# A change to a kernel

A Trainium2 kernel in raw Bass. Each change is traced through the code before it is run; then its result is given, and at the end why.

## The inputs

From the reference program:

~~~python
D_MODEL = 1024
BATCH = 1
SEQ = 256
DEPTH = 2
EPS = 1e-6
A_GROUPS = 4
A_GROUP_DIM = 128
A_CHUNK = 128
A_WIDTH = A_GROUPS * A_GROUP_DIM
B_WINDOWS = (2, 4, 8, 16)
B_GROUPS = 4
B_GROUP_DIM = 128
B_WIDTH = B_GROUPS * B_GROUP_DIM
C_HEADS = 8
C_HEAD = 64
C_WIDTH = C_HEADS * C_HEAD
C_DECAY_LORA = 64
C_AAA_LORA = 64
C_GATE_LORA = 128
C_LORA = C_DECAY_LORA + C_AAA_LORA + C_GATE_LORA
C_PROJ = 3 * C_WIDTH + C_LORA
C_GN_EPS = 64e-5
D_HEADS = 8
D_HEAD = 64
D_WIDTH = D_HEADS * D_HEAD
D_GROUPS = 2
D_STATE = 128
D_CONV = 4
D_CHUNK = 128
D_CONV_DIM = D_WIDTH + 2 * D_GROUPS * D_STATE
N_BRANCH = 4
BRANCH_WIDTH = 512
IN_SPLITS = (2 * A_WIDTH, B_WIDTH, C_PROJ, D_WIDTH, D_CONV_DIM, D_HEADS, N_BRANCH * D_MODEL)
IN_DIM = sum(IN_SPLITS)
D_FF = 3584
N_EXPERTS = 8
TOP_K = 2
N_DENSE = (DEPTH + 1) // 2
N_MOE = DEPTH // 2
kernel_name = 'hybrid_gated_4mixer_moe_trunk'
F32 = jnp.float32
~~~

The reference program's inputs, by name, type and shape:

~~~text
x: float32 [1, 256, 1024]
norm_mix_g: float32 [2, 1024]
w_in: float32 [2, 1024, 8968]
a_ln_g: float32 [2, 512]
a_ln_b: float32 [2, 512]
a_w_s: float32 [2, 4, 128, 128]
a_b_s: float32 [2, 4, 128]
b_w_pool: float32 [2, 4, 128, 128]
b_scale: float32 [2, 512]
c_mix: float32 [2, 1792]
c_w0: float32 [2, 512]
c_w2: float32 [2, 64, 512]
c_a0: float32 [2, 512]
c_a2: float32 [2, 64, 512]
c_g2: float32 [2, 128, 512]
c_k_k: float32 [2, 512]
c_k_a: float32 [2, 512]
c_r_k: float32 [2, 8, 64]
c_ln_g: float32 [2, 512]
c_ln_b: float32 [2, 512]
d_conv_w: float32 [2, 4, 1024]
d_conv_b: float32 [2, 1024]
d_dt_bias: float32 [2, 8]
d_a_log: float32 [2, 8]
d_skip: float32 [2, 8]
d_norm_g: float32 [2, 512]
w_branch: float32 [2, 4, 512, 1024]
w_out: float32 [2, 1024, 1024]
norm_ffn_g: float32 [2, 1024]
ffn_w_gate: float32 [1, 1024, 3584]
ffn_w_up: float32 [1, 1024, 3584]
ffn_w_down: float32 [1, 3584, 1024]
moe_router: float32 [1, 1024, 8]
moe_w_gate: float32 [1, 8, 1024, 3584]
moe_w_up: float32 [1, 8, 1024, 3584]
moe_w_down: float32 [1, 8, 3584, 1024]
norm_final_g: float32 [1024]
~~~

## The kernel

This version passes the check below. Parts that the changes do not touch are left out, as marked.

~~~python
from contextlib import ExitStack
import concourse.bass as bass
from concourse import mybir
F32 = mybir.dt.float32
F32R = mybir.dt.float32r
ALU = mybir.AluOpType
ACT = mybir.ActivationFunctionType
AX_X = mybir.AxisListType.X
P = 128
T = 256
D = 1024
DT = D // P
L = 2
# ... lines 14 to 17 left out
H = 8
HEADS = [0, 2, 4, 6, 1, 3, 5, 7]
S_ORDER = [0, 4, 1, 5, 2, 6, 3, 7]
CT = 14
# ... lines 22 to 28 left out
FLOOR = 1e-24
# ... lines 30 to 67 left out
CC_LIST = [("ones", T), ("eps", 1), ("gn_eps", 1), ("ident", P), ("heads", P), ("strict_up", P), ("incl_up", P), ("low2", P), ("up2", P),
           ("off", LEVELS * P), ("slots", CAP), ("slot", 1), ("count", 4 * T), ("reset", 4 * T), ("sel", H * P)]
EARLY = 16
CC, _n = {}, 0
for _name, _k in CC_LIST:
    CC[_name] = _n
    _n += _k
NCC = _n
N_KEPT = CC["count"]
# ... lines 77 to 83 left out
NREP = 3 * 512
M_USES = ([("norm1", 0), ("dt", 1), ("cb", 2), ("xt0", 3), ("xt1", 0), ("bt", 1), ("dtT", 2)]
          + [(f"row{i}", (3 + i) % 4) for i in range(4)]
          + [("st", 3), ("yd0", 0), ("yd1", 1), ("a0", 2), ("a1", 3), ("dn", 0), ("b0", 1), ("b1", 2)]
          + [("cw0", 3), ("cw1", 0), ("ca0", 1), ("ca1", 2), ("cg0", 3), ("cg1", 0), ("ss", 1),
# ... lines 89 to 102 left out
M_USES += [("mu0", 2), ("mu1", 3), ("va", 0), ("vr0", 1), ("vr1", 2)]
# ... lines 104 to 110 left out
def bank_plan(uses):
    total, plan = [0] * 4, {}
    for stage, bank in uses:
        total[bank] += 1
        assert stage not in plan
        plan[stage] = (bank, total[bank])
# ... lines 117 to 124 left out
def trunk(nc, x_in, stream, pp_in, cc_in, sw_in, rep_in, out):
    with ExitStack() as ctx:
        def sb(name, shape):
            return ctx.enter_context(nc.sbuf_tensor(name, shape, F32))
        def sem(name):
            return ctx.enter_context(nc.semaphore(name))
        x = sb("x", [P, DT, T])
        h_at = -(-nc.sbuf_base // 32) * 32
        h = sb("h", [P, DT, T])
        h_high = ctx.enter_context(nc.sbuf_tensor("h_high", [P, DT, T], F32R))
        ring_at = -(-nc.sbuf_base // 32) * 32
# ... lines 136 to 142 stand in the diff
        rstd = sb("rstd", [P, T])
        rms = sb("rms", [P, T])
        small = sb("small", [P, 256])
        arena_at = -(-nc.sbuf_base // 32) * 32
        arena = sb("arena", [P, 31336])
# ... lines 148 to 154 left out
        def tiles(at, n, w=T):
            return area(at, n * w).rearrange("p (n t) -> p n t", n=n)
        def const(name, n=P):
            return cc[:, CC[name]:CC[name] + n]
        def par(l, name, j=0, rows=P):
            return pp[0:rows, l, PP[name] + j:PP[name] + j + 1]
        def block_half(ap, v, odd):
            return ap.rearrange("p s (m two b) -> p s m two b", two=2, b=2 << v)[:, :, :, odd, :]
        def in_block(v, rows=slice(0, P)):
            at = CC["off"] + (v - 1) % LEVELS * P
            return cc[rows, at:at + 64]
        def over(ap, n):
            return ap.unsqueeze(1).to_broadcast([ap.shape[0], n, ap.shape[1]])
        def along(ap, w):
            return ap.unsqueeze(2).to_broadcast([ap.shape[0], ap.shape[1], w])
        ident, ones, heads = const("ident"), const("ones"), const("heads")
# ... lines 171 to 176 left out
        zc = tiles(4096, CT, T + 1)
# ... lines 178 to 187 left out
        ahead = small[:, 120:122]
# ... lines 189 to 215 left out
        gg = tiles(11816, 4)
        oo = tiles(6144, 4)
        kept = small[:, 128:128 + L * CT].rearrange("p (l j) -> p l j", l=L)
        w_log, c_sum, aa, kk = (tiles(20072 + i * 1024, 4) for i in range(4))
# ... lines 220 to 226 stand in the diff
        mg = [tiles(12840, 2), tiles(13352, 2), h[:, 4:6, :], h[:, 6:8, :]]
        mg_low = [part("mg_low0", 12840, [2, T]), part("mg_low1", 13352, [2, T])]
        mg_low += [nc.alloc_sbuf_tensor_at(f"mg_low{i}", [P, 2, T], F32R, offset=h_at + 4 * 512 * i) for i in (2, 3)]
        mg_high = part("mg_high", 15976, [DT, T])
# ... lines 231 to 261 left out
        tok_scale, tok_rms, slot_scale = small[:, 44:46], small[:, 46:48], small[0:CAP, 48:50]
        restart = small[:, 64:80]
        comb_tok = small[:, 82:100].rearrange("p (c e) -> p c e", c=NCH)
        place_tok = small[:, 100:118].rearrange("p (c e) -> p c e", c=NCH)
# ... lines 266 to 288 left out
        v_seq = sem("v_seq")
# ... lines 290 to 292 left out
        S = {n: sem(n) for n in (
# ... lines 294 to 296 left out
            "cum_ready e_ready kr_ready krsq ss_ready ss_sqrt rk_ready ab_ready x_ready "
            "s0_ready cent osq yc_ready gated b_done logits_top probs comb_ready xg_ready scale_ready chosen_ready htok_high_ready htok_low_ready slot_ready back_turned y_low_out rows_in rows_ready rows_turned crow_filled h_again "
           "zg_scaled gu_scaled out_ready counted htok_done flag_ready put_ready back_ready "
            "later_ready sc_later_ready by_head_ready spread_ready sr_ready vr_ready reset_ready y_high_ready y_low_ready mg_high_ready mg_low_ready y_half hg_filled weights_filled hg_high_ready hg_ready silu_tok hid_ready hid_turned eu_high_ready eu_ready y_ready zeroed back_filled back_drained h_split h_split_high gu_part").split()}
# ... lines 301 to 304 left out
        def m_free(eng, l, stage):
            bank, n = M_PLAN[stage]
            if l * M_TOTAL[bank] + n > 1:
                eng.wait_ge(m_drained[bank], l * M_TOTAL[bank] + n - 1)
# ... lines 309 to 318 left out
        def mb(stage):
            return mbank[M_PLAN[stage][0]]
# ... lines 321 to 353 left out
        class Count:
            def __init__(self, eng, own):
                self.eng, self.own, self.n = eng, own, {}
            def add(self, ins, s):
                ins.then_inc(s, 1)
                self.n[id(s)] = self.n.get(id(s), 0) + 1
            def step(self, ins, s=None):
                s = s or self.own
                self.add(ins, s)
                self.eng.wait_ge(s, self.n[id(s)])
        block = ctx.enter_context(nc.Block())
        @block.sync
        def _(sp):
            first = CC["ident"]
            sp.dma_start(cc[:, 0:first], cc_in[:, 0:first]).then_inc(consts_in, 16)
# ... lines 369 to 371 left out
            for s in range(RING):
                sp.dma_start(ring[:, s, :], stream[s]).then_inc(landed[s], 16)
                if s == 1:
                    sp.dma_start(sw[:, :], sw_in[0]).then_inc(layer_sw_in, 16)
                    sp.dma_start(cc[:, first:N_KEPT], cc_in[:, first:N_KEPT]).then_inc(all_consts_in, 16)
                    counts = cc_in[:, CC["count"]:CC["count"] + 4 * T].rearrange("p (g t) -> p g t", g=4)
                    sp.dma_start(early[:, :, :], counts[:, :, 0:EARLY]).then_inc(all_consts_in, 16)
                    sp.dma_start(rep[:, :], rep_in[0]).then_inc(layer_in, 16)
# ... lines 380 to 396 left out
        def _(pe):
            pe.wait_ge(consts_in, 16)
            def mm(o, a, b, start=True, stop=True):
                return pe.matmul(o, a, b, start=start, stop=stop, skip_group_check=True)
# ... lines 401 to 407 left out
            def fill(l, stage, last):
                last.then_inc(m_filled[M_PLAN[stage][0]], 1)
            def feature_sum(l, stage, mat, src, n, scale=1):
                m_free(pe, l, stage)
                for j in range(n):
                    last = mm(mb(stage)[:, 0:T], mat, src[:, j, :], j == 0, j == n - 1)
                fill(l, stage, last)
            def two_banks(l, name, lhs, rhs):
                for i in range(2):
                    m_free(pe, l, f"{name}{i}")
                    for j in (2 * i, 2 * i + 1):
                        last = mm(mb(f"{name}{i}")[:, (j % 2) * T:(j % 2 + 1) * T], lhs(j), rhs(j))
                    fill(l, f"{name}{i}", last)
# ... lines 421 to 430 stand in the diff
                    last = pe.transpose(mb(stage)[:, i * P:(i + 1) * P], src, ident)
                fill(l, stage, last)
            def step_rows(l):
                pe.wait_ge(layer_sw_in, 16 * (l + 1))
                m_free(pe, l, "dt")
# ... lines 436 to 439 left out
                fill(l, "dt", last)
            def project(l, lo, hi):
                for n in range(lo, hi):
# ... lines 443 to 456 left out
                    if name == "v":
# ... lines 458 to 462 left out
                        for c in range(NCH):
                            for k in range(4):
                                tc = slice(c * P, (c + 1) * P)
# ... lines 466 to 487 left out
            def mixer_d_rows(l):
                pe.wait_ge(S["conv_silu"], l + 1)
                m_free(pe, l, "cb")
# ... lines 491 to 495 left out
                fill(l, "cb", last)
# ... lines 497 to 500 left out
                m_free(pe, l, "dtT")
                for i, src in enumerate((d_dt, d_cs)):
                    for c in range(NCH):
                        last = pe.transpose(mb("dtT")[:, (2 * i + c) * H:(2 * i + c + 1) * H], src[:, c * P:(c + 1) * P],
                                            ident[0:H, 0:H])
                fill(l, "dtT", last)
                for i in range(4):
                    m_free(pe, l, f"row{i}")
                    for j in range(2):
                        hd = 2 * i + j
                        last = mm(mb(f"row{i}")[:, j * T:(j + 1) * T], ident[0:H, hd:hd + 1].to_broadcast([H, P]), d_cs)
                    fill(l, f"row{i}", last)
# ... lines 513 to 522 left out
            def mixer_d_states(l):
                m_done(pe, l, "bt")
                pe.wait_ge(S["xde_ready"], l + 1)
                m_free(pe, l, "st")
                for g in range(2):
                    last = mm(mb("st")[:, g * T:(g + 1) * T], btok[:, g, :], xde[:, g * T:(g + 1) * T])
                fill(l, "st", last)
            def mixer_d_out(l, c):
                pe.wait_ge(S["mt_ready"], 2 * (NCH * l + c + 1))
                m_free(pe, l, f"yd{c}")
# ... lines 533 to 541 left out
                fill(l, f"yd{c}", last)
# ... lines 543 to 546 left out
            def mixer_a(l):
                pe.wait_ge(S["wm_ready"], l + 1)
                for c in range(NCH):
                    pe.wait_ge(S["vn_ready"], NCH * l + c + 1)
                    m_free(pe, l, f"a{c}")
# ... lines 552 to 554 left out
                    fill(l, f"a{c}", last)
            def mixer_b(l):
                pe.wait_ge(S["pooled"], l + 1)
                two_banks(l, "b", lambda j: sw[:, SW["pool"] + j * P:SW["pool"] + (j + 1) * P], lambda j: yB[:, j, :])
            def mixer_c(l):
                def side(point):
                    merge_quarters(l, *SIDE_AT[point])
                side("cw")
# ... lines 563 to 570 stand in the diff
                pe.wait_ge(S["by_head_ready"], 1)
                head_sums(l, "ss", tmp1)
                side("bo")
                pe.wait_ge(S["rk_ready"], l + 1)
                two_banks(l, "bo", lambda j: heads, lambda j: tmp2[:, j, :])
                for c in range(NCH):
                    turn(l, f"vt{c}", [zc[:, 8 + j, 1 + c * P:1 + (c + 1) * P] for j in range(4)])
                side("sr")
                pe.wait_ge(S["spread_ready"], l + 1)
                pe.wait_ge(S["sr_ready"], l + 1)
# ... lines 581 to 585 left out
                for c in range(NCH):
                    tc = slice(c * P, (c + 1) * P)
                    half = lambda hd: slice(64 * (hd % 2), 64 * (hd % 2) + 64)
                    for q in range(2):
                        m_free(pe, l, f"n{q}{c}")
                    for i in range(4):
                        for q in range(2):
                            hd = HEADS[4 * q + i]
                            last = mm(mb(f"n{q}{c}")[:, i * P:(i + 1) * P], ar[half(hd), hd // 2, c, 0, :], nb[half(hd), hd // 2, tc])
                            if i == 3:
                                fill(l, f"n{q}{c}", last)
                    for p in range(4):
                        two = S_ORDER[2 * p:2 * p + 2]
                        for slot in two:
                            m_free(pe, l, f"s{slot}{c}")
                        for i, src in enumerate((nb, ka)):
                            for slot in two:
                                hd, st_ = HEADS[slot], f"s{slot}{c}"
                                both = ar[half(hd), hd // 2, c, :, :].rearrange("p a t -> p (a t)")
                                last = mm(mb(st_)[:, i * T:(i + 1) * T], src[half(hd), hd // 2, tc], both)
                                if i:
                                    fill(l, st_, last)
                        if p:
                            side(f"s{p}{c}")
                    for v in range(LEVELS - 1):
# ... lines 611 to 618 left out
                        m_free(pe, l, f"t{v}{c}")
# ... lines 620 to 624 left out
                        fill(l, f"t{v}{c}", last)
                        pe.wait_ge(S["later_ready"], level)
                        m_free(pe, l, f"z{v}{c}")
                        for i in range(4):
                            last = pe.transpose(mb(f"z{v}{c}")[:, i * P:(i + 1) * P], later[:, 2 * i:2 * i + 2, :].rearrange("p s b -> p (s b)"), ident)
                        fill(l, f"z{v}{c}", last)
# ... lines 631 to 633 left out
                        for g in range(2):
                            m_free(pe, l, f"x{g}{v}{c}")
                        for i in range(4):
                            for g in range(2):
                                rows = slice(64 * g, 64 * g + 64)
                                last = mm(mb(f"x{g}{v}{c}")[:, i * 64:(i + 1) * 64], zz[rows, i, :], tp[rows, i, :])
                                if i == 3:
                                    fill(l, f"x{g}{v}{c}", last)
# ... lines 642 to 723 left out
                head_sums(l, "va", tiles(7696, 4))
                side("vr")
                pe.wait_ge(S["vr_ready"], l + 1)
# ... lines 727 to 908 left out
            def gather(pair, first=False):
# ... lines 910 to 918 left out
                for i in range(0, 4, some):
                    for src in (htok_high, htok_low):
                        if first:
                            pe.wait_ge(S["htok_high_ready"], i + 2)
                            pe.wait_ge(S["htok_low_ready"], 1 if i == 0 and src is htok_high else i + 2)
# ... lines 924 to 1092 left out
        def _(act):
# ... lines 1094 to 1097 left out
            gn_eps = cc[:, CC["gn_eps"]:CC["gn_eps"] + 1]
            def drain(l, stage, ins):
                q.add(ins, m_drained[M_PLAN[stage][0]])
            def norm(x_done, stage_filled, root, sq=sq, total=mbank[0]):
                A(small[:, 63:64], eps, ACT.Sqrt).then_inc(a_seq, 1)
# ... lines 1103 to 1108 left out
            def evacuate(l, units):
                for unit in units:
                    name, i = unit
                    act.wait_ge(chunks_used, unit_chunk(l, unit) + 1)
                    src = gb(unit)[:, :]
# ... lines 1114 to 1127 left out
                    else:
                        act.wait_ge(S["kept_ready"], 1)
                        for j in range(2):
                            q.add(A(zc[:, 2 * i + j, 1:T + 1], two[:, j, :], ACT.Copy, scale=kept[:, l, 2 * i + j:2 * i + j + 1]), S["zc_kept"])
                        continue
                    q.add(ins, g_drained[G_PLAN[unit][0]])
            def mixer_d_dt(l):
                act.wait_ge(S["dt_raw"], l + 1)
                q.step(A(d_abs, d_raw, ACT.Abs))
                q.step(A(d_abs, d_abs, ACT.Exp, scale=-1.0))
                q.step(A(ahead[0:H, 0:1], par(l, "a_log", rows=H), ACT.Exp))
                q.step(A(d_ln, d_abs, ACT.Ln, bias=1.0), S["dt_exp"])
            def mixer_d(l):
# ... lines 1141 to 1145 left out
                drain(l, "bt", A(btok[:, :, :], mb("bt")[:, 0:T].rearrange("p (g n) -> p g n", g=2), ACT.Copy))
                q.step(A(small[:, 63:64], eps, ACT.Exp))
# ... lines 1148 to 1155 left out
                drain(l, "st", A(st[:, :, :], mb("st")[:, :].rearrange("p (g n) -> p g n", g=2), ACT.Copy))
# ... lines 1157 to 1163 left out
                drain(l, "dn", A(rms[:, :], mb("dn")[:, 0:T], ACT.Sqrt, scale=1.0 / 512, bias=eps))
            def mixer_a(l):
                act.wait_ge(S["v_stats"], l + 1)
                q.add(A(small[:, 16:18], small[:, 16:18], ACT.Sqrt, bias=eps), S["v_std"])
            def mixer_b(l):
                for i in range(2):
                    filled(act, l, f"b{i}")
                    for j in range(2):
                        ins = A(yB[:, 2 * i + j, :], mb(f"b{i}")[:, j * T:(j + 1) * T], ACT.Copy, scale=par(l, "b_scale", 2 * i + j))
                        (q.add(ins, a_seq) if j == 0 else drain(l, f"b{i}", ins))
            def mixer_c(l):
# ... lines 1175 to 1179 left out
                q.add(A(zc[0:64, 12, 1:T + 1], zc[0:64, 12, 1:T + 1], ACT.Tanh), S["lora_ready"])
                q.add(A(zc[:, 13, 1:T + 1], zc[:, 13, 1:T + 1], ACT.Sigmoid), S["lora_ready"])
                side("cw")
                act.wait_ge(S["kr_ready"], l + 1)
                q.add(A(tmp1[:, :, :], kk[:, :, :], ACT.Square), S["krsq"])
                for name, dst, bias in (("cw", w_log, "w0"), ("ca", aa, "a0")):
                    for i in range(2):
                        filled(act, l, f"{name}{i}")
                        for j in range(2):
                            ins = A(dst[:, 2 * i + j, :], mb(f"{name}{i}")[:, j * T:(j + 1) * T], ACT.Sigmoid,
                                    bias=par(l, bias, 2 * i + j))
                            (q.add(ins, a_seq) if j == 0 else drain(l, f"{name}{i}", ins))
                for i in range(2):
                    filled(act, l, f"cg{i}")
                    drain(l, f"cg{i}", A(gg[:, 2 * i:2 * i + 2, :], mb(f"cg{i}")[:, :].rearrange("p (j t) -> p j t", j=2), ACT.Copy))
                act.wait_ge(S["cum_ready"], l + 1)
                q.add(A(e_in[:, :, :], c_sum[:, :, :], ACT.Exp), S["e_ready"])
                q.add(A(e_neg[:, :, :], c_sum[:, :, :], ACT.Exp, scale=-1.0), S["e_ready"])
                q.add(A(e_ex[:, :, :], w_log[:, :, :], ACT.Exp), S["e_ready"])
                q.add(A(small[:, 28:32], small[:, 28:32], ACT.Exp), S["e_ready"])
# ... lines 1200 to 1206 stand in the diff
                    drain(l, f"vt{c}", A(cv[:, c, :], mb(f"vt{c}")[:, :], ACT.Copy))
                side("sr")
                z_highs(l, SIDE_AT["kt"][0] // 2 + N_SLOTS)
                for i, name in enumerate(("kt", "nt")):
                    filled(act, l, name)
                    drain(l, name, A(kbt[:, i, :], mb(name)[:, :], ACT.Copy))
                side("kt")
                for c in range(NCH):
                    side(f"s1{c}", f"s3{c}")
                    for v in range(LEVELS):
# ... lines 1217 to 1228 left out
                        for g, st_ in enumerate((f"z{v}{c}", f"y{v}{c}") if v == LEVELS - 1 else (f"z{v}{c}",)):
                            filled(act, l, st_)
                            drain(l, st_, A(zz[:, 4 * g:4 * g + 4, :], mb(st_)[:, :].rearrange("p (i t) -> p i t", i=4), ACT.Copy))
# ... lines 1232 to 1241 left out
                    for i in range(2):
                        drain(l, f"W{i}{c}", A(wb[:, i * T:(i + 1) * T], mb(f"W{i}{c}")[:, 0:T], ACT.Copy))
                    side(f"U{c}")
                    filled(act, l, f"U{c}")
                    drain(l, f"U{c}", A(ub, mb(f"U{c}")[:, :], ACT.Copy))
                    side(f"O{c}")
                    filled(act, l, f"O{c}")
                    drain(l, f"O{c}", A(oo[:, :, c * P:(c + 1) * P], mb(f"O{c}")[:, :].rearrange("p (j t) -> p j t", j=4), ACT.Copy))
                side("mu")
                act.wait_ge(S["cent"], 2 * (l + 1))
# ... lines 1252 to 1258 stand in the diff
                    n = highs[0] - 2 * l * N_LATE
                    m, b = n // 2, n % 2
                    c = chunk0(l) + NZ + m
                    act.wait_ge(landed[c % RING], 16 * (c // RING + 1))
# ... lines 1263 to 1266 left out
            def y_split(l, branch):
                for i in range(2):
                    if branch == 2:
                        act.wait_ge(S["yc_ready"], 2 * l + i + 1)
                    two = slice(2 * i, 2 * i + 2)
                    A(y_high[:, two, :], (yA, yB, yC, yD)[branch][:, two, :], ACT.Copy).then_inc(S["y_high_ready"], 1)
            def gates(l, lo, hi):
                for q4 in range(lo, hi):
# ... lines 1275 to 1286 left out
                    if (step, i) == (2, 0):
                        m_done(act, l, "b0")
                        m_done(act, l, "b1")
                        act.wait_ge(a_seq, q.n[id(a_seq)])
# ... lines 1291 to 1386 left out
            for l in range(L):
                norm(lambda i: act.wait_ge(ffn_drained, FT + i + 1) if l else act.wait_ge(x_loaded[i], 16), lambda: filled(act, l, "norm1"),
                     lambda ins: drain(l, "norm1", ins))
# ... lines 1390 to 1417 left out
                if l == 0:
                    act.dma_start(rep[:, :], rep_in[1]).then_inc(layer_in, 16)
                    act.wait_ge(chunks_used, unit_chunk(l, ("pj", 7, 0)) + 1)
                    high(1)
                if l == 0:
                    norm(lambda i: g_done(act, l, ("out", i)), lambda: filled(act, l, "norm2"), lambda ins: drain(l, "norm2", ins))
                    split_h(1)
                    dense()
                else:
# ... lines 1427 to 1434 left out
                    drain(l, "norm2", A(tok_rms, mbank[0][:, 0:2 * E:E], ACT.Sqrt, scale=1.0 / D, bias=eps))
                    act.wait_ge(S["scale_ready"], 1)
                    for i in range(2):
                        for c in range(NCH):
                            act.wait_ge(S["htok_done"], 2 * i + c + 1)
                            A(htok_high[:, c, i * 512:(i + 1) * 512], gbank[2 * i + c][:, :], ACT.Copy,
                              scale=tok_scale[:, c:c + 1]).then_inc(S["htok_high_ready"], 1)
# ... lines 1442 to 1492 left out
        def _(dve):
# ... lines 1494 to 1501 left out
            def drain(stage, ins):
                q.add(ins, m_drained[M_PLAN[stage][0]])
# ... lines 1504 to 1507 left out
            def scale(dst, bank, done):
# ... lines 1509 to 1518 left out
            def mixer_d_dt(l):
                filled(dve, l, "dt")
                drain("dt", V.tensor_scalar(d_raw, mb("dt")[0:H, 0:T], par(l, "dt_bias", rows=H), None, ALU.add))
# ... lines 1522 to 1531 left out
            def mixer_d_conv(l):
                for i in range(4):
                    g_done(dve, l, ("xbc", i))
                for k in range(4):
                    z_low(l, 8 + k)
                    for j in range(8):
# ... lines 1538 to 1540 left out
                        else:
                            ins = V.scalar_tensor_tensor(conv[:, j, :], xbc[:, j, k:k + T], w, conv[:, j, :], ALU.mult, ALU.add)
# ... lines 1543 to 1548 left out
            def mix(l, i):
                unit = ("c", i)
                dve.wait_ge(S["zc_kept"], CT * l + 2 * i + 2)
                for j in range(2):
                    z = zc[:, 2 * i + j, 2:T + 1]
                    ins = V.scalar_tensor_tensor(z, gb(unit)[:, j * T:(j + 1) * T - 1], par(l, "mix", 2 * i + j), z, ALU.mult, ALU.add)
                    q.add(ins, g_drained[G_PLAN[unit][0]] if j else v_seq)
            def mixer_d(l):
# ... lines 1557 to 1559 left out
                drain("cb", TT(cbm[:, :, :], mb("cb")[:, :].rearrange("p (i t) -> p i t", i=4), over(up, 4), ALU.mult))
                filled(dve, l, "dtT")
                drain("dtT", V.tensor_copy(area(17256, 32), mb("dtT")[:, 0:32]))
                m_done(dve, l, "dtT")
                for c in range(NCH):
                    filled(dve, l, f"xt{c}")
                    drain(f"xt{c}", TT(xd[:, c, :].rearrange("p (h d) -> p h d", h=H),
                                       mb(f"xt{c}")[:, :].rearrange("p (h d) -> p h d", h=H), along(tok[:, 0, c, :], 64), ALU.mult))
                for i in range(4):
# ... lines 1569 to 1575 left out
                    drain(f"row{i}", TT(d_end[:, 2 * i:2 * i + 2].unsqueeze(2), row[:, :, P - 1:P], tok[:, 1, 0, 2 * i:2 * i + 2].unsqueeze(2),
# ... lines 1577 to 1587 left out
                q.step(TT(xde.rearrange("p (h d) -> p h d", h=H), xd[:, 0, :].rearrange("p (h d) -> p h d", h=H), along(d_end, 64), ALU.mult),
# ... lines 1589 to 1604 left out
                for c in range(NCH):
# ... lines 1606 to 1608 left out
                    for j in range(4):
                        ins = V.scalar_tensor_tensor(yD[:, j, c * P:(c + 1) * P], conv[:, j, c * P:(c + 1) * P], par(l, "skip", j),
                                                     mb(f"yd{c}")[:, j * P:(j + 1) * P], ALU.mult, ALU.add)
                        (q.add(ins, v_seq) if j < 3 else drain(f"yd{c}", ins))
                m_done(dve, l, "yd1")
                m_done(dve, l, "yd0")
                dve.wait_ge(v_seq, q.n[id(v_seq)])
# ... lines 1616 to 1621 left out
                q.step(V.reciprocal(rstd[:, :], rms[:, :]))
                for j in range(4):
                    ins = V.scalar_tensor_tensor(yD[:, j, :], yD[:, j, :], par(l, "norm_d", j), rstd[:, :], ALU.mult, ALU.mult)
                    (q.add(ins, v_seq) if j == 0 else q.add(ins, S["yd_ready"]))
                dve.wait_ge(S["yd_ready"], q.n[id(S["yd_ready"])])
            def mixer_a(l):
# ... lines 1628 to 1631 left out
                for c in range(NCH):
                    g_done(dve, l, ("v", c))
                    q.step(V.bn_stats(small[:, 6 * c:6 * c + 6], vtok[:, c, :]))
                    q.step(V.bn_aggr(small[:, 12 + 20 * c:14 + 20 * c], small[:, 6 * c:6 * c + 6]))
                    q.step(V.tensor_copy(small[:, 16 + c:17 + c], small[:, 13 + 20 * c:14 + 20 * c]), S["v_stats"] if c else None)
                dve.wait_ge(S["v_std"], l + 1)
                q.step(V.reciprocal(small[:, 16:18], small[:, 16:18]))
                for c in range(NCH):
                    v = vtok[:, c, :]
                    q.step(V.tensor_scalar(v, v, small[:, 12 + 20 * c:13 + 20 * c], small[:, 16 + c:17 + c], ALU.subtract, ALU.mult))
                    q.step(TT(v, v, rep[:, 0:512], ALU.mult))
                    q.step(TT(v, v, rep[:, 512:1024], ALU.add), S["vn_ready"])
            def mixer_a_out(l):
                for i in range(2):
                    g_done(dve, l, ("u", i))
                for c in range(NCH):
                    filled(dve, l, f"a{c}")
                    y = yA[:, :, c * P:(c + 1) * P]
                    drain(f"a{c}", TT(y, mb(f"a{c}")[:, :].rearrange("p (g t) -> p g t", g=4),
                                      rep[:, 1024:1536].rearrange("p (g t) -> p g t", g=4), ALU.add))
                    m_done(dve, l, f"a{c}")
                    q.step(TT(y, y, u[:, :, c * P:(c + 1) * P], ALU.mult), S["ya_ready"])
            def mixer_c(l):
                def side(first, last=None):
                    products(l, SIDE_AT[first][0], SIDE_AT[last or first][1])
                z_lows(l, N_SLOTS)
                mix(l, 6)
# ... lines 1659 to 1665 stand in the diff
                r, k, v = zc[:, 0:4, 1:T + 1], zc[:, 4:8, 1:T + 1], zc[:, 8:12, 1:T + 1]
                for j in range(4):
                    ins = V.tensor_scalar(kk[:, j, :], k[:, j, :], par(l, "k_k", j), None, ALU.mult)
                    (q.add(ins, v_seq) if j < 3 else q.step(ins, S["kr_ready"]))
                dve.wait_ge(v_seq, q.n[id(v_seq)])
                z_lows(l, 6)
                side("cw")
# ... lines 1673 to 1679 left out
                mid = small[:, 20:28]
                q.step(V.tensor_scalar(mid.unsqueeze(2), by_chunk(c_sum)[:, :, P - 1:P], 0.5, None, ALU.mult))
                q.step(TT(by_chunk(c_sum), by_chunk(c_sum), along(mid, P), ALU.subtract))
                q.step(TT(small[:, 28:32], small[:, 20:28:2], small[:, 21:28:2], ALU.add))
# ... lines 1684 to 1686 left out
                m_done(dve, l, "ca1")
                for j in range(4):
                    q.add(V.tensor_scalar(k2[:, j, :], aa[:, j, :], -1.0, par(l, "k_a", j), ALU.add, ALU.mult), v_seq)
                dve.wait_ge(v_seq, q.n[id(v_seq)])
                for j in range(4):
# ... lines 1692 to 1698 stand in the diff
                    if j < 3:
                        q.add(ins, v_seq)
                    else:
                        q.step(ins, S["rk_ready"])
                dve.wait_ge(v_seq, q.n[id(v_seq)])
                side("ss", "bo")
# ... lines 1705 to 1711 stand in the diff
                    drain(f"bo{i}", TT(bv[:, 2 * i:2 * i + 2, :], mb(f"bo{i}")[:, :].rearrange("p (j t) -> p j t", j=2),
                                       v[:, 2 * i:2 * i + 2, :], ALU.mult))
                arj = ar.rearrange("p j c a t -> p (j c) a t")
                rc = r.rearrange("p j (c t) -> p j c t", c=NCH)
                q.add(TT(ar[:, :, :, 1, :], rc, e_in.rearrange("p j (c t) -> p j c t", c=NCH), ALU.mult), v_seq)
                z_lows(l, 12)
                for i in range(2):
                    filled(dve, l, f"sr{i}")
                    drain(f"sr{i}", TT(kk[:, 2 * i:2 * i + 2, :], mb(f"sr{i}")[:, :].rearrange("p (j t) -> p j t", j=2),
# ... lines 1721 to 1723 left out
                q.add(TT(arj[:, :, 0, :], by_chunk(kk), by_chunk(e_ex), ALU.mult), v_seq)
# ... lines 1725 to 1728 left out
                mask = cc[:, CC["strict_up"]:CC["strict_up"] + 2 * P]
                for c in range(NCH):
                    for g in range(2):
                        four = slice(4 * g, 4 * g + 4)
# ... lines 1733 to 1735 left out
                        drain(f"n{g}{c}", TT(xx[:, four, :], mb(f"n{g}{c}")[:, :].rearrange("p (i t) -> p i t", i=4), over(const("low2"), 4), ALU.mult))
                    for n, slot in enumerate(S_ORDER):
                        if n == 4:
                            for g in range(2):
                                four = slice(4 * g, 4 * g + 4)
                                m_done(dve, l, f"n{g}{c}")
                                q.step(TT(xx[:, four, :], xx[:, four, :], over(ident, 4), ALU.add), S["x_ready"])
                        st_ = f"s{slot}{c}"
                        filled(dve, l, st_)
                        drain(st_, TT(sc[:, slot, :, :].rearrange("p (b a) t -> p b (a t)", b=2), mb(st_)[:, :].rearrange("p (b f) -> p b f", b=2), over(mask, 2), ALU.mult))
                    z_lows(l, SIDE_AT[f"s3{c}"][1] // 2 + 2)
                    side(f"s1{c}", f"s3{c}")
                    for lv in range(LEVELS):
                        z_lows(l, SIDE_AT[f"z{lv}{c}"][1] // 2 + 3)
                        filled(dve, l, f"t{lv}{c}")
                        if lv < LEVELS - 1:
                            drain(f"t{lv}{c}", TT(tp[:, :, :], mb(f"t{lv}{c}")[:, 0:T].rearrange("p (i t) -> p i t", i=4),
                                                  over(in_block(lv), 4), ALU.mult))
                        else:
                            drain(f"t{lv}{c}", V.tensor_copy(tt[64:P, :, 0:64], mb(f"t{lv}{c}")[64:P, :].rearrange("p (i t) -> p i t", i=H)))
# ... lines 1756 to 1759 left out
                        if lv < LEVELS - 1:
                            for g in range(2):
# ... lines 1762 to 1767 left out
                                drain(f"x{g}{lv}{c}", TT(to, mb(f"x{g}{lv}{c}")[:, 0:T].rearrange("p (s m b) -> p s m b", s=4, b=2 << lv), to, ALU.add))
                        else:
# ... lines 1770 to 1772 left out
                            drain(f"x{lv}{c}", V.tensor_copy(zz[0:64, :, 64:P], mb(f"x{lv}{c}")[0:64, :].rearrange("p (i t) -> p i t", i=H)))
# ... lines 1774 to 1776 left out
                    if c == 0:
                        filled(dve, l, "S")
                        drain("S", TT(s0[:, :, :], mb("S")[:, 0:256].rearrange("p (j f) -> p j f", j=4), along(small[:, 28:32], 64), ALU.mult))
# ... lines 1780 to 1787 left out
                for i in range(2):
                    o2 = oo[:, 2 * i:2 * i + 2, :].rearrange("p j t -> p (j t)")
                    drain(f"mu{i}", V.scalar_tensor_tensor(o2, mb(f"mu{i}")[:, :], -1.0 / 64, o2, ALU.mult, ALU.add))
                    m_done(dve, l, f"mu{i}")
                    q.add(marker(), S["cent"])
# ... lines 1793 to 1799 stand in the diff
                    filled(dve, l, f"vr{i}")
                    drain(f"vr{i}", TT(oo[:, 2 * i:2 * i + 2, :], mb(f"vr{i}")[:, :].rearrange("p (j t) -> p j t", j=2),
                                       oo[:, 2 * i:2 * i + 2, :], ALU.mult))
                for i in range(2):
                    m_done(dve, l, f"vr{i}")
                for j in range(4):
                    q.add(V.tensor_scalar(oo[:, j, :], oo[:, j, :], par(l, "ln_g", j), par(l, "ln_b", j), ALU.mult, ALU.add), v_seq)
                dve.wait_ge(v_seq, q.n[id(v_seq)])
# ... lines 1808 to 1812 left out
                for i in range(2):
                    two = slice(2 * i, 2 * i + 2)
# ... lines 1815 to 1825 left out
            def y_lows(l, branch):
                for i in range(2):
                    dve.wait_ge(S["y_high_ready"], 2 * (4 * l + MERGE_ORDER.index(branch)) + i + 1)
                    two = slice(2 * i, 2 * i + 2)
# ... lines 1830 to 1997 left out
            def router():
# ... lines 1999 to 2001 left out
                q.add(V.memset(small[:, 82:118], 0.0), v_seq)
# ... lines 2003 to 2008 left out
                v1, v2, dd = small[:, 32:34], small[:, 34:36], small[:, 36:38]
                p1, p2_ = small[:, 40:42], small[:, 42:44]
                logits = mbank[1][:, 0:16].rearrange("p (c e) -> p c e", c=NCH)
                def pick(lg, top, first):
                    q.step(V.tensor_reduce(top, lg, AX_X, ALU.max))
                    q.step(TT(r3(4), lg, along(top, E), ALU.is_equal))
# ... lines 2015 to 2018 left out
                q.step(V.reciprocal(tok_scale, tok_rms), S["scale_ready"])
# ... lines 2020 to 2027 left out
                q.add(V.tensor_reduce(small[:, 80:81], mbank[1][:, 32:40], AX_X, ALU.max), v_seq)
# ... lines 2029 to 2032 left out
                dve.wait_ge(v_seq, q.n[id(v_seq)])
                q.step(V.tensor_scalar(small[:, 80:81], small[:, 80:81], CAP + 0.5, None, ALU.is_gt))
                q.step(V.tensor_copy(flag[:, 0:1], small[:, 80:81]), S["flag_ready"])
                dve.wait_ge(S["probs"], 1)
                q.add(TT(r3(4), r3(1), along(p1, E), ALU.mult), v_seq)
                q.step(TT(r3(5), r3(2), along(p2_, E), ALU.mult))
                q.step(TT(comb_tok[:, :, 0:E], r3(4), r3(5), ALU.add), S["comb_ready"])
                V.memset(back.bitcast(F32), 0.0).then_inc(S["back_ready"], 1)
            def htok_lows(i, c):
                dve.wait_ge(S["htok_high_ready"], 2 * i + c + 1)
                two = slice(i * 512, (i + 1) * 512)
                V.scalar_tensor_tensor(htok_low[:, c, two], gbank[2 * i + c][:, :], tok_scale[:, c:c + 1], htok_high[:, c, two],
                                       ALU.mult, ALU.subtract).then_inc(S["htok_low_ready"], 1)
            def again():
                own = Count(dve, S["rows_ready"])
                for c in range(NCH):
                    own.step(V.tensor_scalar(rstd[:, c * P:(c + 1) * P], ident, tok_scale[:, c:c + 1], None, ALU.mult))
# ... lines 2050 to 2058 left out
            for l in range(L):
# ... lines 2060 to 2065 left out
                for i in range(4):
                    split_h(2 * l, i)
                dve.wait_ge(chunks_used, chunk0(l) + 1)
                scale(zg[:, 0:2, :], gb(("zg", 0)), S["zg_scaled"])
                for n in range(2, 8):
# ... lines 2071 to 2080 stand in the diff
                        q.step(TT(in_block(0, rows), square("low2"), square("up2"), ALU.add))
                        q.step(TT(in_block(0, rows), in_block(0, rows), square("ident"), ALU.add))
                        for lv in range(1, LEVELS - 1):
                            q.step(TT(in_block(lv, rows), in_block(lv - 1, rows), square("off", lv - 1), ALU.add))
                    q.step(V.tensor_scalar(kept[:, :, :], pp[:, :, PP["mix"]:PP["mix"] + CT], -1.0, 1.0, ALU.mult, ALU.add), S["kept_ready"])
# ... lines 2086 to 2099 left out
            def last_norm(n):
                dve.wait_ge(m_drained[0], L * M_TOTAL[0] + 1 + n)
                q.step(V.reciprocal(rstd[:, :], rms[:, :]))
                for k in range(DT):
                    q.add(V.scalar_tensor_tensor(h[:, k, :], x[:, k, :], par(0, "norm_final", k), rstd[:, :], ALU.mult, ALU.mult), S["out_ready"])
# ... lines 2105 to 2116 left out
def kernel(x, norm_mix_g, w_in, a_ln_g, a_ln_b, a_w_s, a_b_s, b_w_pool, b_scale, c_mix, c_w0, c_w2, c_a0, c_a2, c_g2,
# ... lines 2118 to 2164 left out
    rep = np.zeros((L, P, NREP), np.float32)
# ... lines 2166 to 2186 left out
    cc = np.zeros((P, NCC), np.float32)
# ... lines 2188 to 2201 left out
~~~

## The check

Each version is built for the chip and then run in the instruction-level simulator with its race detector on. The run must end, and the outputs must be finite and agree with the reference within bounds. A version can fail by a data race, a semaphore race, a deadlock, NaN or inf, wrong values, a read of memory that it has not written, or a refusal by the build. The simulator fills memory that was never written with NaN and refuses most reads of bytes that still belong to an earlier tile.

## Change 1, to the kernel above

~~~diff
--- before.py
+++ after.py
@@ -136,7 +136,7 @@
         ring = sb("ring", [P, RING, CW])
         cc = sb("cc", [P, N_KEPT])
         early = sb("early", [P, 4, EARLY])
-        by_head = sb("by_head", [P, 4, H])
+        by_head = sb("by_head", [P, 32])
         pp = sb("pp", [P, L, NPP])
         sw = sb("sw", [P, NSW])
         rep = sb("rep", [P, NREP])
@@ -220,7 +220,7 @@
         e_in, e_neg, e_ex = (tiles(7696 + i * 1024, 4) for i in range(3))
         k2 = tiles(10792, 4)
         reset = area(8720, 1024)
-        spread = rep[0:H, 1024:1536]
+        spread = rep[:, 1024:1024 + 2 * P]
         tmp1 = tiles(18024, 4)
         tmp2 = tiles(19048, 4)
         sg = rep[:, 0:1024].rearrange("p (b f) -> p b f", b=2)
@@ -421,10 +421,16 @@
             def head_sums(l, stage, src):
                 m_free(pe, l, stage)
                 for j in range(4):
-                    last = mm(mb(stage)[0:H, 0:T], by_head[:, j, :], src[:, j, :], j == 0, j == 3)
+                    last = mm(mb(stage)[32 * j:32 * j + 32, 0:T], by_head[:, :], src[:, j, :])
                 fill(l, stage, last)
             def over_heads(l, name):
-                two_banks(l, name, lambda j: spread[:, j * P:(j + 1) * P], lambda j: rstd[0:H, :])
+                for i in range(2):
+                    m_free(pe, l, f"{name}{i}")
+                for j in (0, 2, 1, 3):
+                    rows = slice(64 * (j // 2), 64 * (j // 2) + 64)
+                    last = mm(mb(f"{name}{j // 2}")[:, (j % 2) * T:(j % 2 + 1) * T], spread[rows, (j % 2) * P:(j % 2 + 1) * P], rstd[rows, :])
+                    if j % 2:
+                        fill(l, f"{name}{j // 2}", last)
             def turn(l, stage, parts):
                 m_free(pe, l, stage)
                 for i, src in enumerate(parts):
@@ -563,8 +569,17 @@
                 pe.wait_ge(S["lora_ready"], 2 * (l + 1))
                 w2 = sw[0:64, SW["w2a2"]:SW["w2a2"] + 512]
                 a2 = sw[64:P, SW["w2a2"]:SW["w2a2"] + 512]
-                two_banks(l, "cw", lambda j: w2[:, j * P:(j + 1) * P], lambda j: zc[0:64, 12, 1:T + 1])
-                two_banks(l, "ca", lambda j: a2[:, j * P:(j + 1) * P], lambda j: zc[64:P, 12, 1:T + 1])
+                for i in range(2):
+                    m_free(pe, l, f"cw{i}")
+                    m_free(pe, l, f"ca{i}")
+                    for j in range(2):
+                        tc, mc = slice(j * T, (j + 1) * T), slice((2 * i + j) * P, (2 * i + j + 1) * P)
+                        last = mm(mb(f"cw{i}")[:, tc], w2[:, mc], zc[0:64, 12, 1:T + 1])
+                        if j:
+                            fill(l, f"cw{i}", last)
+                        last = mm(mb(f"ca{i}")[:, tc], a2[:, mc], zc[64:P, 12, 1:T + 1])
+                        if j:
+                            fill(l, f"ca{i}", last)
                 two_banks(l, "cg", lambda j: sw[:, SW["g2"] + j * P:SW["g2"] + (j + 1) * P], lambda j: zc[:, 13, 1:T + 1])
                 side("ss")
                 pe.wait_ge(S["krsq"], l + 1)
@@ -1200,7 +1215,7 @@
                 side("ss")
                 filled(act, l, "ss")
                 m_done(act, l, "ss")
-                q.add(A(rstd[0:H, :], rstd[0:H, :], ACT.Sqrt), S["ss_sqrt"])
+                q.add(A(rstd[:, :], rstd[:, :], ACT.Sqrt), S["ss_sqrt"])
                 side("bo")
                 for c in range(NCH):
                     filled(act, l, f"vt{c}")
@@ -1252,7 +1267,7 @@
                 q.add(A(tiles(7696, 4)[:, :, :], oo[:, :, :], ACT.Square), S["osq"])
                 side("va")
                 filled(act, l, "va")
-                drain(l, "va", A(rstd[0:H, :], mb("va")[0:H, 0:T], ACT.Sqrt, scale=1.0 / 64, bias=gn_eps[0:H]))
+                drain(l, "va", A(rstd[:, :], mb("va")[:, 0:T], ACT.Sqrt, scale=1.0 / 64, bias=gn_eps))
                 side("vr")
             def z_highs(l, upto):
                 while highs[0] < 2 * l * N_LATE + min(upto, 2 * N_LATE):
@@ -1659,7 +1674,10 @@
                 y_lows(l, 0)
                 for c in range(NCH):
                     m_done(dve, l, f"a{c}")
-                q.step(V.tensor_copy(spread.rearrange("p (h m) -> p h m", h=H), along(ident[0:H, 0:H], 64)), S["spread_ready"])
+                for o in range(2):
+                    q.add(V.tensor_reduce(small[:, 54 + 2 * o:56 + 2 * o], ident.rearrange("p (h q) -> p q h", q=64)[:, 32 * o:32 * o + 2, :], AX_X, ALU.add), v_seq)
+                dve.wait_ge(v_seq, q.n[id(v_seq)])
+                q.step(V.tensor_copy(spread.rearrange("p (a m) -> p a m", a=4), along(small[:, 54:58], 64)), S["spread_ready"])
                 for i in range(CT // 2):
                     g_done(dve, l, ("c", i))
                 dve.wait_ge(S["pooled"], l + 1)
@@ -1692,7 +1710,7 @@
                     q.add(V.scalar_tensor_tensor(k2[:, j, :], k2[:, j, :], 1.0, k[:, j, :], ALU.add, ALU.mult), v_seq)
                 dve.wait_ge(v_seq, q.n[id(v_seq)])
                 filled(dve, l, "ss")
-                drain("ss", V.tensor_scalar(rstd[0:H, :], mb("ss")[0:H, 0:T], FLOOR, None, ALU.max))
+                drain("ss", V.tensor_scalar(rstd[:, :], mb("ss")[:, 0:T], FLOOR, None, ALU.max))
                 z_lows(l, 9)
                 for j in range(4):
                     ins = V.scalar_tensor_tensor(tmp2[:, j, :], r[:, j, :], par(l, "r_k", j), k2[:, j, :], ALU.mult, ALU.mult)
@@ -1705,7 +1723,7 @@
                 dve.wait_ge(S["e_ready"], 4 * (l + 1))
                 q.step(TT(ka[:, :, :], k2[:, :, :], e_neg[:, :, :], ALU.mult))
                 dve.wait_ge(S["ss_sqrt"], l + 1)
-                q.step(V.reciprocal(rstd[0:H, :], rstd[0:H, :]), S["sr_ready"])
+                q.step(V.reciprocal(rstd[:, :], rstd[:, :]), S["sr_ready"])
                 z_lows(l, 11)
                 for i in range(2):
                     filled(dve, l, f"bo{i}")
@@ -1793,7 +1811,7 @@
                 z_lows(l, SIDE_AT["va"][1] // 2 + 2)
                 side("mu", "va")
                 m_done(dve, l, "va")
-                q.step(V.reciprocal(rstd[0:H, :], rstd[0:H, :]), S["vr_ready"])
+                q.step(V.reciprocal(rstd[:, :], rstd[:, :]), S["vr_ready"])
                 side("vr")
                 z_lows(l, SIDE_END // 2 + 3)
                 for i in range(2):
@@ -2071,10 +2089,8 @@
                     z_low(l, n)
                 dve.wait_ge(all_consts_in, 32)
                 if l == 0:
-                    q.step(V.memset(by_head[:, :, :], 0.0))
-                    for j in range(4):
-                        ins = V.tensor_copy(by_head[:, j, 2 * j:2 * j + 2], cc[:, CC["heads"]:CC["heads"] + P:64])
-                        (q.step(ins, S["by_head_ready"]) if j == 3 else q.add(ins, v_seq))
+                    q.step(V.memset(by_head[:, :], 0.0))
+                    q.step(V.tensor_copy(by_head[:, 0:2], cc[:, CC["heads"]:CC["heads"] + P:64]), S["by_head_ready"])
                     for g in range(2):
                         rows, at = slice(64 * g, 64 * g + 64), 64 * g
                         square = lambda name, lv=0: cc[rows, CC[name] + lv * P + at:CC[name] + lv * P + at + 64]
~~~

### Trace

1. Hunks in order.
 - `by_head` becomes `[P, 32]` instead of `[P, 4, H]`.
 - `spread` becomes `rep[:, 1024:1280]` instead of `rep[0:8, 1024:1536]`.
 - `head_sums` writes four 32-partition strips of one bank; `over_heads` contracts 64 rows and alternates two banks.
 - `cw` and `ca` are interleaved on PE, banks 3/0 and 1/2.
 - ACT `Sqrt` for `ss` and `va` covers all 128 rows of `rstd`, with the whole `gn_eps` column.
 - DVE builds `small[:, 54:58]` by two reduces and copies it into `spread`.
 - The DVE drain of `ss` and both reciprocals cover 128 rows.
 - `by_head` is built by one memset and one copy.

2. `by_head` size: 4 x 8 = 32 floats before, 32 after, so no address moves. Build: `q.step(V.memset(by_head[:, :], 0.0))` waits for itself, then `V.tensor_copy(by_head[:, 0:2], cc[:, heads:heads+P:64])` takes columns 0 and 64 of the heads matrix, two elements into two. `q.step(..., S["by_head_ready"])` raises that semaphore once, and PE waits `by_head_ready >= 1`. The removed adds to `v_seq` go through `Count`, whose targets follow the adds actually made. `dve.wait_ge(all_consts_in, 32)` precedes it, and both DMAs on that semaphore must be complete for 32. This closes.

3. `head_sums`, j = 0: `mm(mb(stage)[0:32, 0:T], by_head, src[:, 0, :])`. Rows 0 and 1 hold the sums of heads 0 and 1; rows 2 to 31 get zero. j = 1 lands on 32:64, j = 3 on 96:128. So head 2j+h sits in row 32j+h, and all 128 rows are written. Does `start=True` four times in one bank clear an earlier group? The Trainium skill (PSUM) gives the cleared region as the bank times the 32-partition quadrants written, and each strip is exactly one quadrant with M = 32. Nothing accumulates between strips either.

4. Can the four strips collide? All contract 128 rows, so they are column tiles and not different row tiles; the PSUM page says different column tiles may access one bank together. Output starts 0, 32, 64, 96 are the positions which the TensorE page allows. Only the last matmul increments, and matmuls complete in program order by that page, so `fill` covers all four.

5. `spread` contents. `ident.rearrange("p (h q) -> p q h", q=64)` has shape [P, 64, 2]; the slice `32*o:32*o+2` gives [P, 2, 2], and the reduce over X gives [P, 2]. Entry (p, q') is ident[p, 32o+q'] + ident[p, 64+32o+q'], which is 1 when p mod 64 = 32o+q'. So `small[:, 54+a]` with a = 2o+q' marks rows 32(a//2) + a%2 modulo 64. The copy spreads column a to columns 64a..64a+63. Both reduces are added to `v_seq`, followed by `dve.wait_ge(v_seq, q.n[id(v_seq)])`, a full-count wait, before the copy. Operands are fp32 in SBUF and the argument order matches the existing `V.tensor_reduce(top, lg, AX_X, ALU.max)`.

6. `over_heads`. j = 0: rows 0:64, columns 0:128. Rows 0 and 1 select heads 0 and 1 for output partitions 0:64 and 64:128. j = 1: columns 128:256 have a = 2 and 3, so rows 32 and 33, heads 2 and 3. j = 2: rows 64:128, columns 0:128, rows 64 and 65, heads 4 and 5. j = 3: rows 96 and 97, heads 6 and 7. Correct for `sr` and `vr`.

7. Do row tiles meet in one bank? Order is 0, 2, 1, 3: rows 0:64 always go to `{name}0`, rows 64:128 always to `{name}1`. For `vr` these are banks 1 and 2. The banks of `sr` are in left-out plan lines. Fills occur at j = 1 and j = 3, after both writes of that bank. Taking both banks first needs only drains of earlier stages, as both `m_free` calls name predecessors; for `vr` the banks differ, so `vr1` does not wait for `vr0`.

8. Unused rows: could 0 times something be NaN? For `ss`, zero sums become FLOOR = 1e-24 by max, the root is 1e-12 and the reciprocal 1e12, finite; times a zero of `spread` that is 0. For `va`, zero gives sqrt(gn_eps) = about 0.025 and reciprocal about 40, provided the `gn_eps` column is filled in all rows. The fill of `cc` is left out; the operand is declared as a full column `cc[:, ...]`, like `eps`, which is used over all rows.

9. `cw`/`ca`. i = 0: `m_free` for cw0 (bank 3) and ca0 (bank 1); cw uses rows 0:64, ca rows 64:128, in different banks. i = 1: cw1 (bank 0), ca1 (bank 2). Does waiting for ca0 before cw1 make a cycle? Bank 1's earlier use is `b0`, bank 2's is `b1`, drained by ACT `mixer_b`; ACT drains `cw0, cw1, ca0, ca1` in `mixer_c`. Were `mixer_b` behind that on ACT, the earlier kernel would already be unable to fill `ca0` for the ACT drain. Hence b0 does not depend on cw. Each bank gets one fill, at j = 1, in the plan's order. Columns `(2*i+j)*P` match the previous ones. `cg0` on bank 3 and `ss` on bank 1 still go through `m_free`, so no 128-row matmul meets a pending 64-row one there without a drain between.

10. Rows 8 to 127 of `rstd`: who else uses them? The printed `mixer_d` and norm uses touch all rows, rows 0:8 included, so they met the same accesses before. PE reads for `sr` wait on `sr_ready`, for `vr` on `vr_ready`; ACT `Sqrt` of `ss` follows `m_done(act, l, "ss")`. The `va` overwrite by ACT follows `va`, which depends on `oo` and thus on the `sr` drain.

11. Wider `rep` write: `mixer_a_out` reads `rep[:, 1024:1536]` on DVE, and `m_done(dve, l, f"a{c}")` stands right before the new write for both c. `sg` ends at column 1024. The layer-1 reload `act.dma_start(rep[:, :], rep_in[1])` covered rows 0:8 before, with the same ordering against the PE reads. Apart from the layer-0 load of `rep_in[0]`, in rows 8:128 no other printed user of 1024:1280 appears.

12. `small[:, 54:58]`: printed neighbours are 44:50, 63, 64:80, 28:32 and 32:44; none overlaps. Left-out lines might use 50:62, which cannot be settled.

13. Weighing: indices, row tiles, quadrants, semaphore counts and finite values all agree. The riskiest new accesses are the 64-row tiles running side by side, closed by `mb(f"{name}{j // 2}")` tying each row half to its own bank. Residual risk lies in unseen users of `small[:, 54:58]`, in the fill of `gn_eps` and in the builder's treatment of the strip at partition 96. The forecast is a pass.

Verdict before the run: it passes the check (chance of passing: 85 in 100).

### Result

The version passed the check. It also gave the right result on a Trainium2 chip.

## Why change 1 passed

A near version failed with a data race:

~~~text
PsumBankConflict: PSUM bank conflict (core 0): PE WRITE(m2) and the earlier PE WRITE(m2) both use PSUM bank 6, partitions 0-31, and nothing orders them: the earlier instruction is PE instruction #961 and engine PE is only synchronized with PE instructions through #904. PSUM collision: two Tensor Engine matmuls from different row tiles (stationary operands at SBUF partitions 0 and 32, tiling mode 32x128) write the same PSUM bank quadrant (partitions 0-127 and 0-127) without ordering. The PE array runs different row tiles of one tiling mode concurrently; on trn2 this is NRT error 1004 (PSUM_COLLISION) at 4 or more fp32 columns per matmul and silently wrong sums at 1-2 columns.
[cut]
~~~

From that version to this one:

~~~diff
--- before.py
+++ after.py
@@ -221,5 +221,5 @@
         k2 = tiles(10792, 4)
         reset = area(8720, 1024)
-        spread = rep[:, 1024:1024 + P]
+        spread = rep[:, 1024:1024 + 2 * P]
         tmp1 = tiles(18024, 4)
         tmp2 = tiles(19048, 4)
@@ -428,6 +428,6 @@
                     m_free(pe, l, f"{name}{i}")
                 for j in (0, 2, 1, 3):
-                    rows = slice(32 * j, 32 * j + 32)
-                    last = mm(mb(f"{name}{j // 2}")[:, (j % 2) * T:(j % 2 + 1) * T], spread[rows, :], rstd[rows, :])
+                    rows = slice(64 * (j // 2), 64 * (j // 2) + 64)
+                    last = mm(mb(f"{name}{j // 2}")[:, (j % 2) * T:(j % 2 + 1) * T], spread[rows, (j % 2) * P:(j % 2 + 1) * P], rstd[rows, :])
                     if j % 2:
                         fill(l, f"{name}{j // 2}", last)
@@ -1675,6 +1675,8 @@
                 for c in range(NCH):
                     m_done(dve, l, f"a{c}")
-                q.step(V.tensor_reduce(small[:, 54:56], ident.rearrange("p (j q) -> p q j", q=32)[:, 0:2, :], AX_X, ALU.add))
-                q.step(V.tensor_copy(spread.rearrange("p (a m) -> p a m", a=2), along(small[:, 54:56], 64)), S["spread_ready"])
+                for o in range(2):
+                    q.add(V.tensor_reduce(small[:, 54 + 2 * o:56 + 2 * o], ident.rearrange("p (h q) -> p q h", q=64)[:, 32 * o:32 * o + 2, :], AX_X, ALU.add), v_seq)
+                dve.wait_ge(v_seq, q.n[id(v_seq)])
+                q.step(V.tensor_copy(spread.rearrange("p (a m) -> p a m", a=4), along(small[:, 54:58], 64)), S["spread_ready"])
                 for i in range(CT // 2):
                     g_done(dve, l, ("c", i))
~~~

The place easiest to break is `over_heads`, which contracted rows 0:8 for every j before and now contracts rows from two different starts, and so runs as two row tiles. The line that keeps it right is `rows = slice(64 * (j // 2), 64 * (j // 2) + 64)` together with the output `mb(f"{name}{j // 2}")`: both use `j // 2`, so rows 0:64 write only `{name}0` and rows 64:128 only `{name}1`. Within one call of `over_heads`, two matmuls of one bank always share a row tile.

The near version had `rows = slice(32 * j, 32 * j + 32)` with the same bank choice. There j = 0 and j = 1 stand on rows 0 and 32 yet both write `{name}0`. The message reports exactly that: stationary operands at SBUF partitions 0 and 32, mode 32x128, bank 6, unordered. The PSUM page of the Trainium skill gives the same rule: different row tiles may not access one bank at the same time.

To keep 64-row tiles, each must hold two different selectors. Hence `spread` has 256 columns and `small[:, 54:58]` marks row offsets 0, 1, 32, 33 modulo 64, so j = 1 picks heads 2 and 3 and j = 3 picks heads 6 and 7. The interleaved `cw`/`ca` pairs obey the same rule: `w2` rows go to `cw{i}`, `a2` rows to `ca{i}`.

The trace in hindsight. The forecast was right, and step 7 decided it: row half and bank are tied by `j // 2`; step 6 shows that the sums stay right. Step 9's argument holds as well: ACT drains `cw0`, `cw1`, `ca0` and `ca1` in one loop of `mixer_c`, so a `mixer_b` behind that loop would have hung the earlier kernel at `ca0`, and the new wait for `ca0` ahead of `cw1` makes no cycle. Step 12's doubt about `small[:, 54:58]`, step 8's about `gn_eps` rows and step 13's about the strip at partition 96 rested on left-out lines or builder behaviour; the pass, with the right chip result, settles them for this kernel.

To carry over. When a matmul is cut to contract fewer than 128 rows, list for each the start row of its stationary operand, its tiling mode and its output bank, and check that unordered matmuls from different row tiles of one tiling mode never share a bank and quadrant.
